# A change to a kernel

A Trainium2 kernel in Tile. Each change is traced through the code before it is run; then its result is given, and at the end why.

## The inputs

From the reference program:

~~~python
D_MODEL = 1024
BATCH = 1
SEQ = 512
DEPTH = 2
D_FF = 2816
EPS = 1e-6
N_EVEN = (DEPTH + 1) // 2
N_ODD = DEPTH // 2
GLA_HEADS = 4
GLA_VAL = D_MODEL // 2
GLA_DV = GLA_VAL // GLA_HEADS
GLA_DK = GLA_DV // 2
GLA_KEY = GLA_HEADS * GLA_DK
GLA_GATE_RANK = 16
GLA_TAU = 16.0
GLA_CHUNK = 64
POOL_WINDOWS = (2, 4, 8, 16)
POOL_GROUPS = 4
POOL_WIDTH = D_MODEL // 2
POOL_GDIM = POOL_WIDTH // POOL_GROUPS
IN0_WIDTH = 2 * GLA_KEY + 2 * GLA_VAL + GLA_GATE_RANK + POOL_WIDTH
NSA_HDIM = 64
NSA_HEADS = D_MODEL // NSA_HDIM
NSA_KV_GROUPS = 2
NSA_HPG = NSA_HEADS // NSA_KV_GROUPS
NSA_KV = NSA_KV_GROUPS * NSA_HDIM
CMP_BLOCK = 32
CMP_STRIDE = 16
CMP_HIDDEN = 256
SLC_BLOCK = 64
SLC_TOP = 16
WINDOW = 512
Q_BLOCK = 128
IN1_WIDTH = NSA_HEADS * NSA_HDIM + 6 * NSA_KV + 3 * NSA_HEADS
NEG = -1e30
FORCE = 1e4
kernel_name = "hybrid_gla_pool_nsa_macaron"
_first_inputs = setup_inputs
~~~

The reference program's inputs, by name, type and shape:

~~~text
x: float32 [1, 512, 1024]
norm_ffn1: float32 [2, 1024]
ffn1_wg: float32 [2, 1024, 2816]
ffn1_wu: float32 [2, 1024, 2816]
ffn1_wd: float32 [2, 2816, 1024]
norm_mix: float32 [2, 1024]
norm_ffn2: float32 [2, 1024]
ffn2_wg: float32 [2, 1024, 2816]
ffn2_wu: float32 [2, 1024, 2816]
ffn2_wd: float32 [2, 2816, 1024]
a_w_in: float32 [1, 1024, 2064]
a_gate_w2: float32 [1, 16, 256]
a_gate_b: float32 [1, 256]
a_gla_norm: float32 [1, 128]
a_pool_w: float32 [1, 4, 128, 128]
a_pool_scale: float32 [1, 512]
a_w_out: float32 [1, 1024, 1024]
c_w_in: float32 [1, 1024, 1840]
c_cmp_pe: float32 [1, 32, 64]
c_cmpk_w1: float32 [1, 2048, 256]
c_cmpk_w2: float32 [1, 256, 64]
c_cmpv_w1: float32 [1, 2048, 256]
c_cmpv_w2: float32 [1, 256, 64]
c_w_out: float32 [1, 1024, 1024]
final_norm: float32 [1024]
~~~

## The kernel

This version passes the check below. Parts that the changes do not touch are left out, as marked.

~~~python
from contextlib import ExitStack
import concourse.bass as bass
import concourse.tile as tile
from concourse import mybir
F32 = mybir.dt.float32
F32R = mybir.dt.float32r
BF = mybir.dt.bfloat16
U32 = mybir.dt.uint32
AF = mybir.ActivationFunctionType
OP = mybir.AluOpType
AX = mybir.AxisListType
PSUM = bass.MemoryType.PSUM
T = 512
D = 1024
F = 2816
KB = D // 128
FB = F // 128
PARTS = (8, 7, 7)
EPS = 1e-6
C_GATEB, C_GLAN, C_POOLS, C_VANY, C_ROWM, C_PE, C_W2, C_RC = 56, 58, 59, 63, 64, 66, 82, 338
N_VEC = 402
NRAW = 3
VPART = (0, 3, 6, 8)
def unit_shapes():
    out = []
    def ffn(j):
        f0 = 0
        for p, n in enumerate(PARTS):
            for f in range(f0, f0 + n):
                out.append((("g", j, f), 1024, True))
                out.append((("u", j, f), 1024, True))
            for d in range(KB):
                out.append((("d", j, p, d), n * 128, True))
            f0 += n
# ... lines 35 to 61 left out
def build(tc, a, stages=None):
    nc = tc.nc
    ctx = ExitStack()
    with ctx:
        _build(ctx, tc, nc, a, stages)
def _build(ctx, tc, nc, a, stages):
    if stages is None:
        stages = ("f0", "m0", "f1", "f2", "m1", "f3", "fin")
    pool = lambda name, bufs=1, **kw: tc.tile_pool(name=name, bufs=bufs, **kw)
    cst = ctx.enter_context(pool("cst"))
    res = ctx.enter_context(pool("res"))
    xp = ctx.enter_context(pool("xp", 8))
    wp = ctx.enter_context(pool("wp", 3))
    npl = ctx.enter_context(pool("npl", 1))
    ctx.enter_context(tc.manual_schedule())
    V, S, P, TE = nc.vector, nc.scalar, nc.gpsimd, nc.tensor
    f32 = lambda ap: ap.bitcast(F32)
    h = []
    for k in range(KB):
        t = res.tile([128, T], F32, name=f"h{k}")
        h.append(t)
    vec = cst.tile([128, N_VEC], F32, name="vec")
    ident = cst.tile([128, 128], F32, name="ident")
    ones = cst.tile([128, 128], F32, name="ones")
    mhalf = cst.tile([128, 4], F32, name="mhalf")
    V.memset(ones, 1.0)
    zero = cst.tile([128, 64], F32, name="zero")
    V.memset(zero, 0.0)
    V.memset(mhalf, -0.5)
    ones_r = cst.tile([128, 128], F32R, name="ones_r")
    V.tensor_copy(ones_r, ones)
    warm = cst.tile([1, 1], F32, name="warm")
    S.activation(warm, ones[0:1, 0:1], AF.Silu)
    units = [u for u in unit_shapes()]
    def used(key):
        if key[0] in ("g", "u", "d"):
            return f"f{key[1]}" in stages
        if key[0] in ("kc", "vc", "ks", "kw", "vsw", "w1", "qq", "co"):
            return "m1" in stages
        return "m0" in stages
    offs, off = [], 0
    for key, n, sp in units:
# ... lines 104 to 106 left out
    class Stream:
        def __init__(self):
            self.i = self.nd = self.ncv = 0
            self.pool_lo = False
            self.raw, self.hi, self.lo = {}, {}, {}
        def dma_parts(self, parts):
            key, n, sp = units[sel[0]]
            t = wp.tile([128, 1024], F32, name="wr", bufs=NRAW)
            src = bass.AP(tensor=a["wts"].tensor, offset=a["wts"].offset + offs[sel[0]], ap=[[n, 128], [1, n]])
            self.raw[0] = t
            self.nd = 1
            for c in range(parts):
                c = slice(n * c // parts, n * (c + 1) // parts)
                nc.sync.dma_start(t[:, c], src[:, c])
                yield
        def dma(self, upto):
            while self.nd < min(upto, len(sel)):
                j = self.nd
                if j >= NRAW:
                    o = j - NRAW
                    if o >= (self.ncv if units[sel[o]][2] else self.i):
                        return
                key, n, sp = units[sel[j]]
                t = wp.tile([128, 1024], F32, name="wr", bufs=NRAW)
                src = bass.AP(tensor=a["wts"].tensor, offset=a["wts"].offset + offs[sel[j]],
                              ap=[[n, 128], [1, n]])
                nc.sync.dma_start(t[:, :n], src)
                self.raw[j] = t
                self.nd += 1
        def half(self, c0, w=512):
            j = self.ncv
            if j >= len(sel):
                return
            key, n, sp = units[sel[j]]
            if c0 + w >= 1024:
                self.ncv += 1
            if sp and c0 < n:
                if c0 == 0:
                    self.hi[j] = wp.tile([128, 1024], F32R, name="wh")
                    self.lo[j] = wp.tile([128, 1024], F32R, name="wl")
                hi, lo, c = self.hi[j], self.lo[j], slice(c0, min(c0 + w, n))
                if key[0] == "gr":
                    q = hi[:, 0:384].rearrange("p (a b) -> p a b", b=48)
                    r = self.raw[j][:, 0:128].rearrange("p (a b) -> p a b", b=16)
                    S.activation(q[:, :, 0:16], r, AF.Copy)
                    S.activation(q[:, :, 16:32], zero[:, None, 0:16].to_broadcast([128, 8, 16]), AF.Copy)
                    V.tensor_sub(q[:, :, 32:48], r, f32(q[:, :, 0:16]))
                    return
                S.activation(hi[:, c], self.raw[j][:, c], AF.Copy)
                if self.pool_lo:
                    P.tensor_tensor(lo[:, c], self.raw[j][:, c], f32(hi[:, c]), op=OP.subtract)
                else:
                    V.tensor_sub(lo[:, c], self.raw[j][:, c], f32(hi[:, c]))
        def conv(self, upto):
            while self.ncv < min(upto, len(sel)):
                self.half(0)
                self.half(512)
        def next(self, *key):
            j = self.i
            assert units[sel[j]][0] == key, (units[sel[j]][0], key)
            self.i += 1
            self.dma(j + 1)
            self.conv(j + 1)
            return self.hi.pop(j, None), self.lo.pop(j, None), self.raw.pop(j)
        def pump(self, ahead=2):
            self.dma(self.i + ahead)
            self.conv(self.i + ahead)
            self.dma(self.i + 5)
    W = Stream()
    class Norm:
        def __init__(self, gi):
            self.gi = gi
            self.xh, self.xl = [None] * KB, [None] * KB
            self.ssum = npl.tile([128, T], F32, name="ssum")
            self.n = 0
        def split(self, k):
            g = vec[:, self.gi * 8 + k:self.gi * 8 + k + 1]
            xh = xp.tile([128, T], F32R, name="xh")
            xl = xp.tile([128, T], F32R, name="xl")
            S.activation(xh, h[k], AF.Copy, scale=g)
            V.scalar_tensor_tensor(xl, h[k], g, f32(xh), op0=OP.mult, op1=OP.subtract)
            self.xh[k], self.xl[k] = xh, xl
        def square(self, k, eng=P):
            if self.n == 0:
                S.activation(self.ssum, h[k], AF.Square)
            else:
                sq = npl.tile([128, T], F32, name="sq", bufs=2)
                S.activation(sq, h[k], AF.Square)
                eng.tensor_tensor(self.ssum, self.ssum, sq, op=OP.add)
            self.n += 1
        def add(self, k):
            self.split(k)
            self.square(k)
        def add_final(self, k, c):
            g = vec[:, self.gi * 8 + k:self.gi * 8 + k + 1]
            if k < KB - 1:
                self.square(k)
                S.activation(h[k], h[k], AF.Copy, scale=g)
                return
            if c.start == 0:
                self.last = npl.tile([128, T], F32, name="sq", bufs=2)
                self.hg = npl.tile([128, T], F32, name="rstd")
            S.activation(self.last[:, c], h[k][:, c], AF.Square)
            if c.stop == T:
                V.tensor_scalar(self.hg, h[k], g, None, op0=OP.mult)
        def finish1(self, ps):
            self.rcol = rms_cols(self.ssum, 1.0 / D, ps)
            self.dg = rms_diag(self.rcol)
        def finish2(self, ps):
            self.rstd = rms_rows(self.dg, ps, npl, "rstd", 1)
            return self.rstd
    def rms_cols(ssum, scale, ps):
        for i in range(4):
            TE.matmul(ps[:, i:i + 1], ssum[:, i * 128:(i + 1) * 128], ones[:, 0:1], start=True, stop=True)
        var = npl.tile([128, 4], F32, name="var", bufs=2)
        V.tensor_scalar(var, ps[:, 0:4], scale, EPS, op0=OP.mult, op1=OP.add)
        rc = npl.tile([128, 4], F32, name="rc", bufs=2)
        P.tensor_tensor(rc, var, mhalf, op=OP.pow)
        return rc
    def rms_diag(rc):
        hi = npl.tile([128, T], F32R, name="dgh")
        lo = npl.tile([128, T], F32R, name="dgl")
        dg = npl.tile([128, T], F32, name="sq", bufs=2)
        for i in range(4):
            V.tensor_scalar(dg[:, i * 128:(i + 1) * 128], ident, rc[:, i:i + 1], None, op0=OP.mult)
        S.activation(hi, dg, AF.Copy)
        V.tensor_sub(lo, dg, f32(hi))
        return hi, lo
    def rms_rows(dg, ps, pool_, name, bufs):
        TE.matmul(ps, ones_r, dg[0], start=True, stop=False)
        TE.matmul(ps, ones_r, dg[1], start=False, stop=True)
        t = pool_.tile([128, T], F32, name=name, bufs=bufs)
        S.activation(t, ps, AF.Copy)
        return t
    def mm3(out, wh, wl, xh, xl, first, last):
        TE.matmul(out, wh, xh, start=first, stop=False)
        TE.matmul(out, wh, xl, start=False, stop=False)
        TE.matmul(out, wl, xh, start=False, stop=last)
    def proj(out, w, nm, ncol=128, mid=None):
        hi, lo, _ = w
        for k in range(KB):
            if k == 6 and mid:
                mid()
            mm3(out, hi[:, k * ncol:(k + 1) * ncol], lo[:, k * ncol:(k + 1) * ncol],
                nm.xh[k], nm.xl[k], k == 0, k == KB - 1)
    def ffn(j, nm, nxt, split=True, first=False):
        with ExitStack() as c:
# ... lines 254 to 257 left out
            for p, n in enumerate(PARTS):
                ah, al = [], []
                wait = []
                def gate(pg):
                    t1 = wk.tile([128, T], F32, name="t1")
                    V.tensor_mul(t1, pg, nm.rstd)
                    sg = wk.tile([128, T], F32, name="sg")
                    S.activation(sg, t1, AF.Silu)
                    return sg
                def act(pu, sg):
                    t2 = wk.tile([128, T], F32, name="t2")
                    V.tensor_mul(t2, pu, nm.rstd)
                    av = wk.tile([128, T], F32, name="av")
                    V.tensor_mul(av, sg, t2)
                    ahi = ap_.tile([128, T], F32R, name="ahi")
                    alo = ap_.tile([128, T], F32R, name="alo")
                    S.activation(ahi, av, AF.Copy)
                    V.tensor_sub(alo, av, f32(ahi))
                    ah.append(ahi)
                    al.append(alo)
                def norm(step):
                    pn = ps.tile([128, T], F32, name="pn", bufs=1)
                    if step:
                        nm.finish2(pn)
                    else:
                        nm.finish1(pn)
                f1 = 1 if first else 0
                for f in range(f0, f0 + n):
                    pg = ps.tile([128, T], F32, name="pg")
# ... lines 287 to 291 left out
                    pu = ps.tile([128, T], F32, name="pu")
                    proj(pu, W.next("u", j, f), nm, mid=(lambda: norm(1)) if f == f1 else None)
                    wait.append((pg, pu, sg))
                    if f < f1:
# ... lines 296 to 298 left out
                        continue
                    for n_, (g_, u_, s_) in enumerate(wait):
                        s_ = s_ or gate(g_)
                        if n_ == 0:
# ... lines 303 to 306 left out
                for d in range(KB):
                    pd = ps.tile([128, T], F32, name="pd")
# ... lines 309 to 320 left out
    def mixer0(nm, nxt):
        with ExitStack() as c:
# ... lines 323 to 326 left out
            cmask = sb.tile([128, 128], F32, name="cmask")
            nc.sync.dma_start(cmask, a["gmask"])
            gw2 = sb.tile([48, 256], F32, name="gw2")
            nc.sync.dma_start(gw2, a["gw2"])
            one_c = sb.tile([128, 1], F32, name="one_c")
            V.memset(one_c, 1.0)
            smask = se.tile([128, T], F32, name="smask")
# ... lines 334 to 336 left out
            for i in range(4):
                t = sb.tile([128, T], F32, name=f"attT{i}")
                P.memset(t, 0.0)
                attT.append(t)
            def pj():
                return ps.tile([128, T], F32, name="pj", bufs=2)
            def at():
                return ps.tile([128, T], F32, name="at", bufs=2)
            pgr = ps.tile([128, T], F32, name="po", bufs=3)
# ... lines 346 to 357 left out
            grT = se.tile([48, T], F32, name="grT")
            V.tensor_mul(grT, pgr[0:48, :], rstd[0:48, :])
            kT, qT = [], []
            def evac(name, p, scale=None):
                t = se.tile([128, T], F32, name=name)
                if scale is None:
                    V.tensor_mul(t, p, rstd)
                else:
                    V.scalar_tensor_tensor(t, p, scale, rstd, op0=OP.mult, op1=OP.mult)
                return t
# ... lines 368 to 375 left out
            for b in range(2):
                pz = at()
                TE.matmul(pz, gw2[:, b * 128:(b + 1) * 128], grT, start=True, stop=True)
                z = sb.tile([128, T], F32, name="w", bufs=5)
                S.activation(z, pz, AF.Identity, bias=vec[:, C_GATEB + b:C_GATEB + b + 1])
                na = sb.tile([128, T], F32, name="w", bufs=5)
# ... lines 382 to 384 left out
            for b in range(2):
# ... lines 386 to 388 left out
                bt = se.tile([128, T], F32, name=f"bT{b}")
# ... lines 390 to 399 left out
            for b in range(2):
                e = sb.tile([128, T], F32, name="w", bufs=5)
                S.activation(e, bT[b], AF.Exp, scale=1.0 / 16)
                qd = sb.tile([128, T], F32, name=f"qd{b}")
                V.tensor_mul(qd, qT[b], e)
                e2 = sb.tile([128, T], F32, name="w", bufs=5)
                S.activation(e2, bT[b], AF.Exp, scale=-1.0 / 16)
                ki = sb.tile([128, T], F32, name=f"ki{b}")
                V.tensor_mul(ki, kT[b], e2)
                bv = bT[b].rearrange("p (c t) -> p c t", t=64)
                df = sb.tile([128, T], F32, name="w", bufs=5)
# ... lines 411 to 413 left out
                ke = se.tile([128, T], F32, name=f"ke{b}")
                V.tensor_mul(ke, kT[b], df)
                dc = sb.tile([128, 8], F32, name=f"dc{b}")
# ... lines 417 to 421 left out
            def att(hd):
                b, r = divmod(hd, 2)
                p = at()
                for tb in range(4):
                    s = slice(tb * 128, (tb + 1) * 128)
                    TE.matmul(p[:, s], kinv[b][r * 64:(r + 1) * 64, s], qdec[b][r * 64:(r + 1) * 64, s],
                              start=True, stop=True)
                V.copy_predicated(attT[hd].rearrange("p (c t) -> p c t", t=128),
                                  cmask.bitcast(U32)[:, None, :].to_broadcast([128, 4, 128]),
                                  p.rearrange("p (c t) -> p c t", t=128))
            vt = []
            pv = [ps.tile([128, T], F32, name="po", bufs=3) for _ in range(3)] + [pj()]
# ... lines 434 to 445 left out
            for tb in range(4):
                t = sb.tile([128, T], F32, name=f"vt{tb}")
# ... lines 448 to 450 left out
            def kend_t():
                for b in range(2):
                    p = at()
                    for tb in range(4):
                        TE.transpose(p[:, tb * 128:(tb + 1) * 128], kend[b][:, tb * 128:(tb + 1) * 128], ident)
                    t = sb.tile([128, T], F32, name=f"kt{b}")
                    S.activation(t, p, AF.Copy)
                    ketok.append(t)
# ... lines 459 to 461 left out
            pwr = sb.tile([128, 512], F32, name="w", bufs=5)
            nc.sync.dma_start(pwr, a["poolw"])
            pwh = sl.tile([128, 512], F32R, name="pwh")
            pwl = sl.tile([128, 512], F32R, name="pwl")
# ... lines 466 to 468 left out
            for i in range(2):
                t = sl.tile([128, 16 + T], F32, name=f"pp{i}")
                P.memset(t[:, :16], 0.0)
                pp.append(t)
            wsum = [sl.tile([128, 16 + T], F32, name=f"wsum{i}") for i in range(4)]
# ... lines 474 to 476 left out
            def gproj(i):
                p = pj()
                proj(p, W.next("gg", i), nm)
                t = sb.tile([128, T], F32, name="w", bufs=5)
                V.tensor_mul(t, p, rstd)
                sg[i] = sl.tile([128, T], F32, name="sg", bufs=2)
                S.activation(sg[i], t, AF.Silu)
                W.pump()
            mh, ml = [None] * KB, [None] * KB
            win = {}
            def pproj(i):
                p = pj()
                proj(p, W.next("p", i), nm)
                x = pp[i % 2]
                V.tensor_mul(x[:, 16:], p, rstd)
                src, step = x, 1
                for q in range(i + 1):
                    dst = wsum[2 + i % 2] if q == i else wsum[q % 2]
                    P.tensor_tensor(dst[:, 16:], src[:, 16:], src[:, 16 - step:16 - step + T], op=OP.add)
                    src, step = dst, step * 2
                win[i] = (x, src)
                W.pump()
            def pmean(i):
                x, src = win[i]
                t = sb.tile([128, T], F32, name="w", bufs=5)
                V.scalar_tensor_tensor(t, src[:, 16:], 1.0 / (2 << i), x[:, 16:], op0=OP.mult, op1=OP.subtract)
                t2 = sb.tile([128, 16], F32, name="pd2", bufs=2)
                V.tensor_mul(t2, src[:, 16:32], vec[:, C_RC + 16 * i:C_RC + 16 * i + 16])
                V.tensor_sub(t[:, :16], t2, x[:, 16:32])
                ph = sl.tile([128, T], F32R, name="ph")
                pl = sl.tile([128, T], F32R, name="pl")
                S.activation(ph, t, AF.Copy)
                V.tensor_sub(pl, t, f32(ph))
                win[i] = (ph, pl)
            def pmat(i):
                ph, pl = win[i]
                hi, lo = pwh, pwl
                po = pj()
                mm3(po, hi[:, i * 128:(i + 1) * 128], lo[:, i * 128:(i + 1) * 128], ph, pl, True, True)
                sc = vec[:, C_POOLS + i:C_POOLS + i + 1]
                mh[4 + i] = sl.tile([128, T], F32R, name=f"mh{4 + i}")
                ml[4 + i] = sl.tile([128, T], F32R, name=f"ml{4 + i}")
                S.activation(mh[4 + i], po, AF.Copy, scale=sc)
                V.scalar_tensor_tensor(ml[4 + i], po, sc, f32(mh[4 + i]), op0=OP.mult, op1=OP.subtract)
            st = []
            def states(b):
                s = sb.tile([128, 7, 128], F32, name=f"S{b}")
# ... lines 524 to 540 left out
            def o_head(hd):
                b, r = divmod(hd, 2)
                p = ps.tile([128, T], F32, name="po", bufs=3)
# ... lines 544 to 551 left out
                sq = sl.tile([128, T], F32, name="osq")
                S.activation(sq, p, AF.Square)
                og[hd] = (p, sq)
            def o_sum(hd):
                og[hd] += (rms_cols(og[hd][1], 1.0 / 128, at()),)
            def o_diag(hd):
                og[hd] += (rms_diag(og[hd][2]),)
            def o_norm(hd):
                r_ = rms_rows(og[hd][3], ps.tile([128, T], F32, name="pn", bufs=1), sb, "w", 5)
                V.tensor_mul(attT[hd], og[hd][0], r_)
            def o_gate(*hds):
                for hd in hds:
                    t = attT[hd]
                    V.scalar_tensor_tensor(t, t, vec[:, C_GLAN:C_GLAN + 1], sg[hd], op0=OP.mult, op1=OP.mult)
                    mh[hd] = sl.tile([128, T], F32R, name=f"mh{hd}")
                    ml[hd] = sl.tile([128, T], F32R, name=f"ml{hd}")
                    S.activation(mh[hd], t, AF.Copy)
                for hd in hds:
                    V.tensor_sub(ml[hd], attT[hd], f32(mh[hd]))
# ... lines 571 to 606 left out
            o_gate(3)
            def out(d, pd, w, ks_):
                hi, lo, _ = w
                for k in ks_:
                    mm3(pd, hi[:, k * 128:(k + 1) * 128], lo[:, k * 128:(k + 1) * 128], mh[k], ml[k], k == 7, k == 3)
            pds = [(pj(), W.next("ao", 0))]
            out(0, *pds[0], (7, 6, 5, 4, 0, 1, 2))
            W.pump()
            pds.append((pj(), W.next("ao", 1)))
            out(1, *pds[1], (7, 6, 5, 4, 0, 1, 2))
            for d in range(KB):
                if d < 2:
                    pd = pds[d][0]
                    out(d, *pds[d], (3,))
                else:
                    pd = pj()
                    out(d, pd, W.next("ao", d), (7, 6, 5, 4, 0, 1, 2, 3))
                V.tensor_add(h[d], pd, h[d])
                nxt.add(d)
                if d:
                    W.pump()
    def mixer1(nm, nxt):
        with ExitStack() as c:
            sb = c.enter_context(pool("m1s", 1, reuse_waits="tile"))
            kA, kB, VS, V3, KC, VC = {}, {}, {}, {}, {}, {}
            kcr, vcr = {}, {}
            gts = sb.tile([128, 4, 16, 3], F32, name="gts")
            identb = sb.tile([128, 128], BF, name="identb")
            V.tensor_copy(identb, ident)
            negb = sb.tile([128, 128], BF, name="negb")
            VSa = sb.tile([128, 4, 4, 192], F32R, name="VS")
            S.activation(VSa[:, :, :, 128:192].rearrange("p a b c -> p (a b) c"),
                         zero[:, None, :].to_broadcast([128, 16, 64]), AF.Copy)
            V3a = sb.tile([128, 4, 128], F32, name="V3")
            P.memset(V3a[:, :, 64:128], 0.0)
            for br in range(2):
                for g in range(2):
                    kA[br, g] = sb.tile([128, T], F32R, name=f"kA{br}{g}")
                    kB[br, g] = sb.tile([68, T], F32R, name=f"kB{br}{g}")
                    P.dma_start(kB[br, g][64:68, :], a["keyrows"])
                    VS[br, g], V3[br, g] = VSa[:, 2 * br + g], V3a[:, 2 * br + g]
            for g in range(2):
                KC[g] = sb.tile([128, 2, 32], F32, name=f"KC{g}")
                P.memset(KC[g], 0.0)
                for hh in range(2):
                    VC[g, hh] = sb.tile([128, 128], F32R, name=f"VC{g}{hh}")
            op_ = c.enter_context(pool("m1o", 1, reuse_waits="tile"))
            o = [op_.tile([128, T], F32, name=f"o{m}") for m in range(KB)]
            aq = c.enter_context(pool("m1u", 1, reuse_waits="tile"))
            qst, bias, qp = {}, {}, {}
            def qload(m):
                t = aq.tile([128, 4, 2, 32], F32, name="cb", bufs=2)
                nc.sync.dma_start(t, a["cbias"][m])
                bias[m] = t
                qb = []
                for hh in range(2):
                    b_ = aq.tile([68, T], F32R, name="qB", bufs=4)
                    P.dma_start(b_[64:68, :], a["qrows"][2 * m + hh])
                    qb.append(b_)
                qst[m] = [None, None, qb]
            def qproj(m, k, bank=None):
                if k == 0:
                    qp[m] = (bank or ps.tile([128, T], F32, name="X"), W.next("qq", m))
                p, (hi, lo, _) = qp[m]
                mm3(p, hi[:, k * 128:(k + 1) * 128], lo[:, k * 128:(k + 1) * 128], nm.xh[k], nm.xl[k],
                    k == 0, k == KB - 1)
            def qevac(m, step):
                if step == 0:
                    qf = aq.tile([128, T], F32, name="qf", bufs=2)
                    V.scalar_tensor_tensor(qf, qp.pop(m)[0], 0.125, nm.rstd, op0=OP.mult, op1=OP.mult)
                    qst[m][0], qst[m][1] = qf, []
                    return
                hh, step = divmod(step - 1, 3)
                r, r2 = slice(hh * 64, hh * 64 + 64), slice(64 - hh * 64, 128 - hh * 64)
                if step == 0:
                    qst[m][1].append(aq.tile([128, T], F32R, name="qA", bufs=3))
                    S.activation(qst[m][1][hh][r, :], qst[m][0][r, :], AF.Copy)
                    return
                t = qst[m][1][hh]
# ... lines 686 to 689 left out
                else:
                    S.activation(qst[m][2][hh][0:64, :], f32(t[r, :]), AF.Copy)
            pvs = {}
            def values(tb, part, bank=None):
                if part == 0:
                    pvs[tb] = bank or ps.tile([128, T], F32, name="O", bufs=2)
                p = pvs[tb]
                hi, lo, _ = vsw[part]
                for k in range(VPART[part], VPART[part + 1]):
                    c = slice((k - VPART[part]) * 304, (k - VPART[part] + 1) * 304)
                    xh, xl = nm.xh[k][:, tb * 128:(tb + 1) * 128], nm.xl[k][:, tb * 128:(tb + 1) * 128]
                    mm3(p[:, 0:304], xh, xl, hi[:, c], lo[:, c], k == 0, k == KB - 1)
            def values_out(tb):
                p, rc = pvs.pop(tb), rcol[:, tb:tb + 1]
                src = p[:, 0:256].rearrange("p (a b) -> p a b", b=64)
                S.activation(VSa[:, :, tb, 64:128], src, AF.Copy, scale=rc)
                S.activation(gts[:, tb].rearrange("p b c -> p (b c)"), p[:, 256:304], AF.Tanh,
                             scale=rhalf[:, tb:tb + 1])
                if tb == 3:
                    S.activation(V3a[:, :, 0:64], src, AF.Copy, scale=rc)
                V.scalar_tensor_tensor(VSa[:, :, tb, 0:64], src, rc, f32(VSa[:, :, tb, 64:128]),
                                       op0=OP.mult, op1=OP.subtract)
            with ExitStack() as c2:
                s2 = c2.enter_context(pool("m1t", 1, reuse_waits="tile"))
                ps = c2.enter_context(pool("m1p", 2, space=PSUM, reuse_waits="tile"))
                neg = s2.tile([128, 128], F32, name="neg")
                nc.sync.dma_start(neg, a["neg"])
                R, Z = {}, {}
                def pj():
                    return ps.tile([128, T], F32, name="pj", bufs=4)
                def pn():
                    return ps.tile([128, T], F32, name="pn", bufs=2)
                def relay(nmx, p):
                    r = s2.tile([128, 2, 32, 8], F32, name="R" + nmx)
                    for par in range(2):
                        for g in range(2):
                            view = lambda x: x[g * 64:(g + 1) * 64, :].rearrange(
                                "p (n r two) -> p n r two", r=8, two=2)[:, :, :, par]
                            V.tensor_mul(r[par * 64:(par + 1) * 64, g], view(p), view(rstd))
                    R[nmx] = r
                def windows(nmx):
                    z = s2.tile([128, 16, 2, 31], F32, name="Z" + nmx)
                    for s in range(2):
                        V.tensor_add(z[:, 8 * s:8 * s + 8],
                                     R[nmx][:, :, s:s + 31, :].rearrange("p g n r -> p r g n"),
                                     vec[:, C_PE + 8 * s:C_PE + 8 * s + 8][:, :, None, None]
                                     .to_broadcast([128, 8, 2, 31]))
                    Z[nmx] = z
                pn0 = pn()
                pkc = pj()
                proj(pkc, W.next("kc"), nm)
                nm.finish1(pn0)
                W.pump()
                pvc = pj()
                proj(pvc, W.next("vc"), nm)
                rstd = nm.finish2(pn())
                rcol = nm.rcol
                rhalf = s2.tile([128, 4], F32, name="rhalf")
# ... lines 748 to 750 left out
                V.tensor_copy(negb, neg)
                W.pump()
                relay("v", pvc)
                windows("v")
                def keys(br, key):
                    p = pj()
                    proj(p, W.next(key), nm)
                    W.pump(3)
                    kf = s2.tile([128, T], F32, name="kf", bufs=2)
                    V.tensor_mul(kf, p, rstd)
                    k2 = s2.tile([64, T], F32, name="k2", bufs=2)
# ... lines 762 to 768 left out
                def hidden(wi, nmx, i0):
                    if i0 == 0:
                        hbank[wi] = pn()
                    ph = hbank[wi]
                    for i in range(i0, i0 + 2):
                        _, _, raw = W.next("w1", wi, i)
                        for q in range(4):
                            kt = 4 * i + q
                            TE.matmul(ph[0:62, 0:256], Z[nmx][:, kt].rearrange("p a b -> p (a b)"),
                                      raw[:, q * 256:(q + 1) * 256], start=kt == 0, stop=kt == 15)
                        W.pump()
                def gelu(wi):
                    ph = hbank[wi]
                    x = s2.tile([62, 256], F32, name="gx", bufs=2)
                    V.tensor_copy(x, ph[0:62, 0:256])
                    u = aq.tile([62, 256], F32, name="gu", bufs=2)
                    V.tensor_mul(u, x, x)
                    V.tensor_scalar(u, u, 0.044715, 1.0, op0=OP.mult, op1=OP.add)
                    V.tensor_mul(u, u, x)
                    S.activation(u, u, AF.Tanh, scale=0.7978845608028654)
                    V.tensor_scalar(u, u, 1.0, 0.5, op0=OP.add, op1=OP.mult)
                    V.tensor_mul(u, u, x)
                    hid.append(u)
# ... lines 792 to 797 left out
                for k in range(KB):
                    qproj(0, k, bank)
                W.pump()
                gelu(0)
                for e in range(4):
# ... lines 803 to 805 left out
                for part in range(3):
                    vsw.append(W.next("vsw", part))
                    for tb in (3, 2, 1, 0) if part else range(4):
                        if part == 0:
# ... lines 810 to 814 left out
                    if part < 2:
                        W.pump()
                    if part == 0:
                        hidden(1, "v", 2)
                        for e in range(4, 7):
                            qevac(0, e)
                        gelu(1)
                V.tensor_scalar(gts, gts, 0.5, 0.5, op0=OP.mult, op1=OP.add)
                V.tensor_scalar(gts[:, 0, :, 0], gts[:, 0, :, 0], vec[:, C_VANY:C_VANY + 1], None, op0=OP.mult)
                warm = s2.tile([1, 1], F32, name="warm")
                S.activation(warm, zero[0:1, 0:1], AF.Exp)
            hk = aq.tile([128, 2, 64], F32, name="hk")
            hv = aq.tile([128, 2, 2, 4, 32], F32, name="hv")
            P.memset(hv, 0.0)
            def cmp_weights(i):
                pk = ps.tile([128, T], F32, name="T", bufs=2)
# ... lines 831 to 843 left out
                if i == 0:
# ... lines 845 to 850 left out
                    for g in range(2):
                        S.activation(KC[g][64:128, 1, 0:31], pk[0:64, g * 31:(g + 1) * 31], AF.Copy)
                    return
                g = i - 1
# ... lines 855 to 859 left out
                for hh in range(2):
                    S.activation(VC[g, hh][:, 0:64], pk[:, 0:64], AF.Copy, scale=rm[hh])
                for hh in range(2):
                    V.scalar_tensor_tensor(VC[g, hh][:, 64:128], pk[:, 0:64], rm[hh], f32(VC[g, hh][:, 0:64]),
# ... lines 864 to 867 left out
            OFF = (0, 128, 384, 768)
            JX = ((0, 1), (2,), (3,))
            Pt, St, Sb, PT, ob = {}, {}, {}, {}, {}
            def scores(u, x):
                m, hh, br = u
                g = m // 4
                qa, qb = qst[m][1][hh], qst[m][2][hh]
                bk = ps.tile([128, T], F32, name="S", bufs=3)
                def half(w, keys, start, stop):
                    for j in JX[x]:
                        c0 = 256 if j == 1 else 0
                        n = max(256, 128 * (j + 1))
                        TE.matmul(bk[:, c0:c0 + n], w[:, j * 128:(j + 1) * 128], keys[:, 0:n],
                                  start=start and j != 1, stop=stop, skip_group_check=True)
                        Sb[u, j] = bk[:, c0:c0 + (j + 1) * 128]
                half(qa, kA[br, g], True, False)
                if x == 0:
                    d_ = bk.rearrange("p (a b) -> p a b", b=128)[:, 0:4:3, :]
                    TE.matmul(d_, identb, negb[:, None, :].to_broadcast([128, 2, 128]), start=False, stop=False,
                              skip_group_check=True)
                else:
                    j = JX[x][0]
                    TE.matmul(bk[:, j * 128:(j + 1) * 128], identb, negb, start=False, stop=False,
                              skip_group_check=True)
                half(qb, kB[br, g], False, True)
            def rowmax(u, x):
                if x == 0:
                    St[u] = at_.tile([128, 16], F32, name="st", bufs=3)
                    Pt[u] = at_.tile([128, 1280], F32, name="P", bufs=3)
                for j in JX[x]:
                    V.tensor_reduce(St[u][:, j:j + 1], Sb[u, j], axis=AX.X, op=OP.max, negate=True)
            def exps(u, x):
                st = St[u]
                for j in JX[x]:
                    S.activation(Pt[u][:, OFF[j]:OFF[j] + 128 * (j + 1)], Sb.pop((u, j)), AF.Exp,
                                 bias=st[:, j:j + 1], accum_out=st[:, 4 + j:5 + j])
            def weigh(u):
                m, hh, br = u
                st, pt = St.pop(u), Pt[u]
                V.reciprocal(st[:, 8:12], st[:, 4:8])
                V.tensor_mul(st[:, 12:16], st[:, 8:12], gts[:, :, 2 * m + hh, 1 + br])
                for j in range(4):
                    x = pt[:, OFF[j]:OFF[j] + 128 * (j + 1)]
                    P.tensor_scalar(x, x, st[:, 12 + j:13 + j], 1.0, op0=OP.mult, op1=OP.mult)
            KX = ((0,), (1, 3), (2,))
            def transposes(u, x):
                pt = Pt[u]
                bk = ps.tile([128, T], F32, name="T", bufs=2)
                c0 = 0
                for kb in KX[x]:
                    for j in range(kb, 4):
                        TE.transpose(bk[:, c0:c0 + 128], pt[:, OFF[j] + kb * 128:OFF[j] + (kb + 1) * 128], ident)
                        c0 += 128
                PT[u, x] = bk
                if x == 2:
                    del Pt[u]
            def his(u, x):
                bk = PT[u, x]
                n = (512, 384, 256)[x]
                hi = at_.tile([128, n], F32R, name=f"PTh{x}")
                lo = at_.tile([128, n], F32R, name=f"PTl{x}")
                S.activation(hi, bk[:, 0:n], AF.Copy)
                p3 = None
                if x == 1:
                    p3 = at_.tile([128, 128], F32, name="PT3")
                    S.activation(p3, bk[:, 384:512], AF.Copy)
                PT[u, x] = (hi, lo, p3, bk[:, 0:n])
            def lows(u, x):
                hi, lo, _, src = PT[u, x]
                V.tensor_sub(lo, src, f32(hi))
            def pv(u, x):
                m, hh, br = u
                g = m // 4
                hi, lo, p3, _ = PT.pop((u, x))
                if br == 0 and x == 0:
                    ob[m, hh] = ps.tile([128, T], F32, name="O", bufs=2)
                bk = ob[m, hh]
                vs = VS[br, g]
                kb = (0, 1, 2)[x]
                q0 = kb * 128
                TE.matmul(bk[:, q0:512], vs[:, kb, 0:128], hi, start=(br == 0 and kb == 0), stop=False,
                          skip_group_check=True)
                TE.matmul(bk[:, q0:512], vs[:, kb, 64:192], lo, start=False, stop=False, skip_group_check=True)
                if x == 1:
                    TE.matmul(bk[:, 384:512], V3[br, g], p3, start=False, stop=False, skip_group_check=True)
            cm = {}
            def cmp_step(m, step):
                if step == 0:
                    p = ps.tile([128, T], F32, name="S", bufs=3)
                    for j in range(4):
                        TE.matmul(p[:, j * 64:(j + 1) * 64], qst[m][0][:, j * 128:(j + 1) * 128],
                                  KC[m // 4].rearrange("p a b -> p (a b)"), start=True, stop=True)
                    e = at_.tile([128, 8, 32], F32, name="ce", bufs=2)
                    st = at_.tile([128, 3, 8], F32, name="cst", bufs=2)
                    cm[m] = (e, st)
                    V.tensor_add(e, p[:, 0:256].rearrange("p (a b) -> p a b", b=32),
                                 bias[m].rearrange("p a h b -> p (a h) b"))
                elif step == 1:
                    e, st = cm[m]
                    V.tensor_reduce(st[:, 0], e, axis=AX.X, op=OP.max)
                    V.tensor_sub(e, e, st[:, 0][:, :, None].to_broadcast([128, 8, 32]))
                    S.activation(e, e, AF.Exp)
                elif step == 2:
                    e, st = cm[m]
                    V.tensor_reduce(st[:, 1], e, axis=AX.X, op=OP.add)
                    V.reciprocal(st[:, 2], st[:, 1])
                    V.tensor_mul(st[:, 1].rearrange("p (a b) -> p a b", b=2),
                                 st[:, 2].rearrange("p (a b) -> p a b", b=2), gts[:, :, 2 * m:2 * m + 2, 0])
                    P.tensor_tensor(e, e, st[:, 1][:, :, None].to_broadcast([128, 8, 32]), op=OP.mult)
                elif step == 3:
                    e, st = cm[m]
                    p = ps.tile([128, T], F32, name="S", bufs=3)
                    for j in range(4):
                        TE.transpose(p[0:64, j * 128:(j + 1) * 128],
                                     e[:, 2 * j:2 * j + 2].rearrange("p a b -> p (a b)"), ident)
                    cm[m] = p
                else:
                    p = cm[m]
                    t = at_.tile([128, T], F32R, name="PC")
                    S.activation(t[0:64, :], p[0:64, :], AF.Copy)
                    V.tensor_sub(t[64:128, :], p[0:64, :], f32(t[0:64, :]))
                    cm[m] = t
            oq = {}
            def out_head(m, hh, step):
                bk = ob[m, hh]
                if step == 0:
                    TE.matmul(bk, VC[m // 4, hh], cm[m], start=False, stop=True, skip_group_check=True)
                elif step == 1:
                    oq[m, hh] = at_.tile([64, T], F32, name="ox")
                    S.activation(oq[m, hh], bk[64:128, :], AF.Copy)
                else:
                    V.tensor_add(o[m][hh * 64:(hh + 1) * 64, :], bk[0:64, :], oq[m, hh])
            U = [(m, hh, br) for m in range(KB) for hh in range(2) for br in range(2)]
            NU = len(U)
            W.pool_lo = True
            at_t = lambda t: (U[t // 3], t % 3) if 0 <= t < 3 * NU else None
            QEV = ({8: 0, 9: 1, 10: 2, 12: 3, 14: 4, 16: 6, 17: 5}, {11: 0, 12: 1, 13: 2, 14: 3, 16: 4, 17: 6, 18: 5})
            CMP = {5: 0, 6: 1, 8: 2, 11: 3, 12: 4}
            for t in range(-3, 3 * NU + 11):
                m1, k2 = divmod(t + 3, 12)
                m1 += 1
                if at_t(t):
# ... lines 1010 to 1042 left out
                        cmp_step(m - d, CMP[k3 + 12 * d])
                if at_t(t - 1) and at_t(t - 1)[1] == 2:
                    weigh(at_t(t - 1)[0])
                if 0 <= m < KB - 1:
                    if k3 == (4 if m else 6):
                        W.dma(W.i + 2)
                        W.half(0)
                    if k3 == (7 if m else 8):
                        W.half(512)
                        W.dma(W.i + 5)
            W.pool_lo = False
            W.pump()
            att_.close()
            sp = c.enter_context(pool("m1x", 1, reuse_waits="tile"))
            oh, ol = [], []
            for m in range(KB):
                a_ = sp.tile([128, T], F32R, name=f"oh{m}")
                b_ = sp.tile([128, T], F32R, name=f"ol{m}")
                S.activation(a_, o[m], AF.Copy)
                V.tensor_sub(b_, o[m], f32(a_))
                oh.append(a_)
                ol.append(b_)
            for d in range(KB):
                pd = ps.tile([128, T], F32, name="T", bufs=2)
                hi, lo, _ = W.next("co", d)
                for k in range(KB):
                    mm3(pd, hi[:, k * 128:(k + 1) * 128], lo[:, k * 128:(k + 1) * 128], oh[k], ol[k],
                        k == 0, k == KB - 1)
                V.tensor_add(h[d], pd, h[d])
                nxt.add(d)
                W.pump()
    gains = {"f0": 0, "f1": 4, "m0": 2, "m1": 3, "f2": 1, "f3": 5, "fin": 6}
    nc.sync.dma_start(vec[:, 0:56], a["vec"][:, 0:56])
    first = W.dma_parts(4)
    for k in range(KB):
        nc.sync.dma_start(h[k], a["xt"][k])
        if k % 2 == 0:
            next(first, None)
    next(first, None)
    nc.gpsimd.dma_start(ident, a["ident"])
    nc.gpsimd.dma_start(vec[:, 56:N_VEC], a["vec"][:, 56:N_VEC])
    W.dma(3)
    nm = Norm(gains[stages[0]])
    for k in range(KB):
        if stages[0] != "fin":
            nm.split(k)
        if k % 2 == 0:
            W.half(128 * k, 256)
    W.pump()
    for k in range(4 if stages[0][0] == "f" else KB):
        nm.square(k, V)
    for i, s in enumerate(stages):
        if s == "fin":
            with ExitStack() as c:
                ps = c.enter_context(pool("zp", 8, space=PSUM, reuse_waits="tile"))
                ob_ = c.enter_context(pool("zo", 1, reuse_waits="tile"))
                bank = [ps.tile([128, T], F32, name="o") for _ in range(8)]
                bank[1], bank[6] = bank[6], bank[1]
                p = bank[7]
                def sums(x, first):
                    for tb in range(4):
                        TE.matmul(p[:, tb:tb + 1], x[:, tb * 128:(tb + 1) * 128], ones[:, 0:1],
                                  start=first and tb == 0, stop=not first, skip_group_check=True)
                def trans(k, tbs=range(4)):
                    for tb in tbs:
                        c0 = k % 4 * 128
                        TE.transpose(bank[tb + k // 4 * 4][:, c0:c0 + 128], h[k][:, tb * 128:(tb + 1) * 128], ident)
# ... lines 1110 to 1112 left out
                trans(1)
                sums(nm.last, False)
                for k in range(2, 4):
                    trans(k)
                var = npl.tile([128, 4], F32, name="var", bufs=2)
                V.tensor_scalar(var, p[:, 0:4], 1.0 / D, EPS, op0=OP.mult, op1=OP.add)
                rc = npl.tile([128, 4], F32, name="rc", bufs=2)
                P.tensor_tensor(rc, var, mhalf, op=OP.pow)
# ... lines 1121 to 1124 left out
                for n in range(8):
                    t = ob_.tile([128, T], F32, name=f"ot{n}")
                    for c0, c1 in ((0, 256), (256, T)) if n == 0 else ((0, T),):
                        if n % 2:
                            V.tensor_scalar(t[:, c0:c1], bank[n][:, c0:c1], rc[:, n % 4:n % 4 + 1], None, op0=OP.mult)
                        else:
                            S.activation(t[:, c0:c1], bank[n][:, c0:c1], AF.Copy, scale=rc[:, n % 4:n % 4 + 1])
                        (nc.scalar if n % 2 else nc.sync).dma_start(
                            a["out"][n % 4 * 128:(n % 4 + 1) * 128, n // 4 * 512 + c0:n // 4 * 512 + c1], t[:, c0:c1])
            break
        last = i == len(stages) - 1
        nxt = Norm(gains[stages[i + 1]] if not last else 0)
        sp = last or stages[i + 1] != "fin"
        if s[0] == "f":
            ffn(int(s[1]), nm, nxt, sp, i == 0)
        elif s == "m0":
            mixer0(nm, nxt)
        else:
            mixer1(nm, nxt)
        nm = nxt
        if last:
            out = a["out"].rearrange("(k a) d -> k (a d)", k=KB).rearrange("k (p t) -> k p t", t=T)
            for k in range(KB):
                nc.sync.dma_start(out[k], h[k])
def layout(i):
    import numpy as np
    A = lambda n: np.asarray(i[n])
# ... lines 1152 to 1155 left out
    ffw = [(A(f"ffn{1 + (j % 2)}_wg")[j // 2], A(f"ffn{1 + (j % 2)}_wu")[j // 2], A(f"ffn{1 + (j % 2)}_wd")[j // 2])
           for j in range(4)]
    fs = [sum(PARTS[:p]) for p in range(len(PARTS))]
    wout, cout = A("a_w_out")[0], A("c_w_out")[0]
    w1 = [A("c_cmpk_w1")[0], A("c_cmpv_w1")[0]]
    for key, n, sp in unit_shapes():
        t = key[0]
        if t in ("g", "u"):
# ... lines 1164 to 1216 left out
    slopes = np.array([2.0 ** (-8.0 * (k + 1) / 16) for k in range(16)], dtype=f).reshape(8, 2).T.reshape(16)
    def split(v):
        b = v.astype(f).view(np.uint32)
        hi = (b & np.uint32(0xFFFFF000)).view(f)
        return hi, v.astype(f) - hi
    qrows = np.zeros((16, 4, T), f)
    for n in range(16):
        hi, lo = split(-slopes[n] * t.astype(f))
# ... lines 1225 to 1240 left out
def kernel(**inputs):
# ... lines 1242 to 1246 left out
    for name, v in layout(inputs).items():
        v = np.ascontiguousarray(v)
        arrays[f"in_{name}_dram"] = v
        args[name] = nc.dram_tensor(f"in_{name}_dram", v.shape, mybir.dt.from_np(v.dtype), kind="ExternalInput").ap()
    args["out"] = nc.dram_tensor("out_0_dram", (T, D), F32, kind="ExternalOutput").ap()
# ... lines 1252 to 1257 left out
~~~

## The check

Each version is built for the chip and then run in the instruction-level simulator with its race detector on. The run must end, and the outputs must be finite and agree with the reference within bounds. A version can fail by a data race, a semaphore race, a deadlock, NaN or inf, wrong values, a read of memory that it has not written, or a refusal by the build. The simulator fills memory that was never written with NaN and refuses most reads of bytes that still belong to an earlier tile. Tile gives a tile its slot at its first write; tiles of one tag take their slots in the order in which the code first writes them, while other ready work may be reordered; a deadlock over slots is found when the kernel is built. The race detector takes semaphore waits and drains, with what follows from them, as order. Queue order serves between TensorE's matmuls and transposes, except in the row-tile case below; on another engine it does not order a compute instruction's write after an earlier compute instruction's read, whatever the distance. It also counts as data races, when nothing orders them, two engines on one PSUM bank and 32-partition quadrant, reads included; two matmuls from different row tiles of one tiling mode into one bank and quadrant; and two Pool instructions in which different Q7 cores both read or both write the same 16 partitions, the cores being counted from each operand's start partition. A wait on an engine's compute instruction covers its earlier compute instructions. Most reads of SBUF or PSUM bytes last written under another tensor's name are refused, padding included.

## Change 1, to the kernel above

~~~diff
--- before.py
+++ after.py
@@ -660,7 +660,7 @@
                 bias[m] = t
                 qb = []
                 for hh in range(2):
-                    b_ = aq.tile([68, T], F32R, name="qB", bufs=4)
+                    b_ = aq.tile([128, T], F32R, name="qB", bufs=4)
                     P.dma_start(b_[64:68, :], a["qrows"][2 * m + hh])
                     qb.append(b_)
                 qst[m] = [None, None, qb]
@@ -889,7 +889,7 @@
                     j = JX[x][0]
                     TE.matmul(bk[:, j * 128:(j + 1) * 128], identb, negb, start=False, stop=False,
                               skip_group_check=True)
-                half(qb, kB[br, g], False, True)
+                half(qb[0:68, :], kB[br, g], False, True)
             def rowmax(u, x):
                 if x == 0:
                     St[u] = at_.tile([128, 16], F32, name="st", bufs=3)
@@ -1003,6 +1003,27 @@
             at_t = lambda t: (U[t // 3], t % 3) if 0 <= t < 3 * NU else None
             QEV = ({8: 0, 9: 1, 10: 2, 12: 3, 14: 4, 16: 6, 17: 5}, {11: 0, 12: 1, 13: 2, 14: 3, 16: 4, 17: 6, 18: 5})
             CMP = {5: 0, 6: 1, 8: 2, 11: 3, 12: 4}
+            oh, ol, pds = {}, {}, {}
+            def osplit(m, pool_, tags):
+                oh[m], ol[m] = (pool_.tile([128, T], F32R, name=n_, bufs=b_) for n_, b_ in tags)
+                S.activation(oh[m], o[m], AF.Copy)
+                V.tensor_sub(ol[m], o[m], f32(oh[m]))
+            def oproj(d, k0, k1):
+                if d not in pds:
+                    pds[d] = (ps.tile([128, T], F32, name="T" if d > 2 else "S" if d else "X",
+                                      bufs=2 if d > 2 else 3 if d else 1), W.next("co", d))
+                pd, (hi, lo, _) = pds[d]
+                for k in range(k0, k1):
+                    mm3(pd, hi[:, k * 128:(k + 1) * 128], lo[:, k * 128:(k + 1) * 128], oh[k], ol[k],
+                        k == 0, k == KB - 1)
+            FILL = [(78 + 3 * m, osplit, m, xp, (("xh", 8), ("xl", 8))) for m in range(4)]
+            FILL += [(92, osplit, 4, aq, (("qA", 3), ("qB", 4))), (95, osplit, 5, aq, (("qA", 3), ("qB", 4))),
+                     (98, osplit, 6, aq, (("qA", 3), ("qB", 4)))]
+            FILL += [(80, W.half, 0), (83, W.half, 512), (86, W.half, 0), (89, W.half, 512)]
+            FILL += [(88 + 2 * k, oproj, 0, k, k + 1) for k in range(4)]
+            FILL += [(97 + k, oproj, 0, 4 + k, 5 + k) for k in range(3)]
+            FILL += [(97 + k, oproj, 1, 2 * k, 2 * k + 2) for k in range(3)] + [(100, oproj, 1, 6, 7)]
+            FILL += [(101 + k, oproj, 2, 2 * k, 2 * k + 2) for k in range(3)] + [(104, oproj, 2, 6, 7)]
             for t in range(-3, 3 * NU + 11):
                 m1, k2 = divmod(t + 3, 12)
                 m1 += 1
@@ -1043,6 +1064,9 @@
                         cmp_step(m - d, CMP[k3 + 12 * d])
                 if at_t(t - 1) and at_t(t - 1)[1] == 2:
                     weigh(at_t(t - 1)[0])
+                for st_ in range(len(FILL)):
+                    if FILL[st_][0] == t:
+                        FILL[st_][1](*FILL[st_][2:])
                 if 0 <= m < KB - 1:
                     if k3 == (4 if m else 6):
                         W.dma(W.i + 2)
@@ -1051,26 +1075,18 @@
                         W.half(512)
                         W.dma(W.i + 5)
             W.pool_lo = False
-            W.pump()
             att_.close()
             sp = c.enter_context(pool("m1x", 1, reuse_waits="tile"))
-            oh, ol = [], []
-            for m in range(KB):
-                a_ = sp.tile([128, T], F32R, name=f"oh{m}")
-                b_ = sp.tile([128, T], F32R, name=f"ol{m}")
-                S.activation(a_, o[m], AF.Copy)
-                V.tensor_sub(b_, o[m], f32(a_))
-                oh.append(a_)
-                ol.append(b_)
+            osplit(KB - 1, sp, (("oh", 1), ("ol", 1)))
             for d in range(KB):
-                pd = ps.tile([128, T], F32, name="T", bufs=2)
-                hi, lo, _ = W.next("co", d)
-                for k in range(KB):
-                    mm3(pd, hi[:, k * 128:(k + 1) * 128], lo[:, k * 128:(k + 1) * 128], oh[k], ol[k],
-                        k == 0, k == KB - 1)
-                V.tensor_add(h[d], pd, h[d])
-                nxt.add(d)
-                W.pump()
+                oproj(d, 0 if d > 2 else KB - 1, KB)
+                V.tensor_add(h[d], pds.pop(d)[0], h[d])
+                if d < 4:
+                    nxt.split(d)
+                nxt.square(d)
+                W.pump(min(d + 1, 2))
+            for d in range(4, KB):
+                nxt.split(d)
     gains = {"f0": 0, "f1": 4, "m0": 2, "m1": 3, "f2": 1, "f3": 5, "fin": 6}
     nc.sync.dma_start(vec[:, 0:56], a["vec"][:, 0:56])
     first = W.dma_parts(4)
~~~

### Trace

1. The hunks in order.
- `qload`: the `"qB"` tile grows from `[68, T]` to `[128, T]`, tag `qB`, 4 slots.
- `scores`: the second `half` gets `qb[0:68, :]`.
- New `osplit`, `oproj` and the `FILL` list. SBUF tags `xh`/`xl` (8 slots each), `qA` (3) and `qB` (4). PSUM tags `X` (1), `S` (3) and `T` (2). Stream units `co` 0 to 2.
- A loop over `FILL` runs after `weigh` and before the `W.dma`/`W.half` lines.
- After the loop, `W.pump()` and the sixteen `oh`/`ol` tiles go. One `osplit(7, sp, ...)` stays. The tail calls `oproj`, defers splits 4 to 7 and pumps `min(d + 1, 2)`.

2. The `qB` tile. Bytes per partition stay 512 × 4 = 2048, so the slot size is unchanged. Rows 64:68 come from `P.dma_start(b_[64:68, :], ...)` and rows 0:64, in the printed branch, from `S.activation(qst[m][2][hh][0:64, :], ...)`. Does anything read rows 68:128? The matmul takes `qb[0:68, :]` and then `w[:, j * 128:...]`, so K = 68 against `kB`, which is `[68, T]`. The unwritten rows are never read under this name. When the tag is used for `ol`, `V.tensor_sub(ol[m], ...)` writes all 128 rows before any matmul.

3. Time scale. `3 * NU` = 96 and `at_t(t)` gives unit t // 3. Head pair m has scores at t = 12m to 12m + 11, taking `scores` at `at_t(t)`. The lines between are left out. For m = 7, hh = 0 ends at t = 89 and hh = 1 at t = 95. `m1 = (t + 3) // 12 + 1` is 7 for t = 69 to 80, the window of `qproj(7, k)`. The first `QEV` table read against `k2` puts `qevac(7, 0)` at t = 77, its first `qA` at 78 and its second at 83.

4. Do `xh`/`xl` slots come free for `osplit(0..3)` at t = 78, 81, 84 and 87? All eight slots hold `nm.xh`, whose last readers are `qproj(7, k)`. At 78 only one slot is needed, that of `nm.xh[0]`, and k = 0 is first in a window that opens at 69 and must finish by the evacuation at 77. From 81 on all eight are free. The exact k schedule is in left-out lines, but a projection ending by 77 cannot leave k = 0 to 78 or later.

5. `qA`. Allocations 13 and 14 belong to m = 6, and 15 and 16 to m = 7. `oh[4]` at 92 needs slot 14, last scored at t = 83. `oh[5]` at 95 needs slot 15, last scored at 89. `oh[6]` at 98 needs slot 16, last scored at 95. `qB`: `ol[4..6]` take 13, 14 and 15, last read at 77, 83 and 89. Each release's readers precede the new write in the program, so no cycle over slots forms. `cmp_step` reads `qst[m][0]`, tag `qf`, which is not recycled here.

6. Is `o[m]` complete when split? The loop ends at t = 106 and the last m = 7 unit starts at 93 to 95, so `out_head` of pair m lies at most 11 steps past 12m + 11. That bounds o[3] at 58, o[4] at 70, o[5] at 82 and o[6] at 94. The splits come at 87, 92, 95 and 98. o[7] is split after the loop.

7. Weight stream. Before the loop `qq` 1 is converted. The pair at m = 0 (k3 = 6, 8) then makes `qq` 2, and the pair at m = 6 (t = 76, 79) makes `co` 0. `FILL` adds `W.half(0)` at 80 and `W.half(512)` at 83 for `co` 1, then 86 and 89 for `co` 2. With ci the index of `co` 0, `W.dma(W.i + 5)` at 79 sees `ncv` = ci + 1 and loads j while j - 3 < ci + 1, so up to `co` 3. Raw `co` 1 and 2 exist when converted, with no `KeyError`. In `wh`/`wl` (3 slots), `co` 1 follows `qq` 6 and `co` 2 follows `qq` 7, read by 80 at the latest. Both are free.

8. `oproj` trips. `co` 0: k = 0..3 at 88, 90, 92, 94, with `oh` 0..3 from 78..87. k = 4, 5, 6 come at 97, 98, 99, with `oh` from 92, 95, 98. `co` 1: 0–1 at 97, 2–3 at 98, 4–5 at 99, 6 at 100. `co` 2: 101, 102, 103, 104. The first `W.next` calls occur in order 0, 1, 2, satisfying its assert. `start` is true only at k = 0 and `stop` only at 7, so each sum is complete, with k = 7 added after the loop. At t = 98 `osplit` 6 stands before the `oproj` entries.

9. PSUM. `X` at 88 follows `qevac(7, 0)` at 77, and no `qq` 8 exists. `S` at 97: prior allocations are scores 94, scores 95 and `cmp_step` 3 at 95. The third back is scores 94. Does its `exps` come before? In the steady loop `cmp_step` 0 takes an extra `S` slot at t = 89, so scores at 90 already need `exps` of 88 to be issued. A lag that short covers 94 by 97. `pds[2]` at 101 takes the next slot, and nothing takes `S` later, since `cmp_step` 4 at 96 only reads. `T` is used only for d > 2, after the last transposes. Each open group owns a whole bank, so another group's `start` cannot clear its bits; the Trainium skill's PSUM page limits a clear to the bank and quadrants written.

10. Tail. d = 0 runs `oproj(0, 7, 8)`, then the add, then `W.pump(1)`: `W.i` = ci + 3, which converts `co` 3 into `co` 0's slot, whose last reader is issued. d = 1 pumps 2, and `co` 4 takes `co` 1's slot. Pumping 2 at d = 0 would have demanded `co` 1's slot early, and `min(d + 1, 2)` avoids that. d = 2 converts nothing new. d = 3 consumes `co` 3 and `co` 5 takes `co` 2's slot. The removed pump before the tail would have needed a fourth slot, so its absence fits.

11. `nxt.split(0..3)` needs four `xh`/`xl` slots while `oh` 0..3 hold four and the old `nm.xh[4..7]` are finished: 8 exactly. Splits 4..7 come after `oproj(7)`, which frees the rest. `nxt.square(d)` runs for all eight, so `ssum` is complete and `self.n` reaches 8.

12. Legality. `osplit` reads SBUF `o[m]` and writes F32R on ScalarE, then VectorE subtracts with operands all starting at partition 0. The quadrant hazard on the skill's VectorE page needs different start quadrants, so it does not apply. GpSimd touches no PSUM in the new code. Space shrinks, since sixteen `m1x` tiles become two. The generator in `osplit` unpacks two items for two targets.

13. Weighing. No printed line gives a fault. The riskiest access is `osplit(0)` at t = 78 taking a slot of `nm.xh`, last read by `qproj(7)`; `m1, k2 = divmod(t + 3, 12)` with `QEV` entry `8: 0` bounds that projection by 77 and places k = 0 well before. The left-out schedule lines leave a small risk of a slot deadlock. The forecast is a pass.

Verdict before the run: it passes the check (chance of passing: 86 in 100).

### Result

The version passed the check.

## Why change 1 passed

A near version deadlocked:

~~~text
DeadlockException: Deadlock detected!
Tile wr_12606 (needed by I-12607, InstDMACopy from kernel.py::133) is waiting for a slot of tag 'wr' (without tag= or offset=, a tile's tag is its name) of pool 'wp' (bufs=3); all of that tag's slots are held by wr_12001, wr_12590, wr_12604.
Tile wh_12592 (needed by I-12594, InstActivation from kernel.py::155) is waiting for a slot of tag 'wh' (without tag= or offset=, a tile's tag is its name) of pool 'wp' (bufs=3); all of that tag's slots are held by wh_11910, wh_12027, wh_12187.
If the tiles on a line above must be live at the same time, raise bufs= for their tag or give some of them another tag.
[cut]
~~~

From that version to this one:

~~~diff
--- before.py
+++ after.py
@@ -1076,5 +1076,4 @@
                         W.dma(W.i + 5)
             W.pool_lo = False
-            W.pump()
             att_.close()
             sp = c.enter_context(pool("m1x", 1, reuse_waits="tile"))
@@ -1086,5 +1085,5 @@
                     nxt.split(d)
                 nxt.square(d)
-                W.pump()
+                W.pump(min(d + 1, 2))
             for d in range(4, KB):
                 nxt.split(d)
~~~

The place most easily broken is the three-slot `wh`/`wl` ring. After the loop, `co` 0, 1 and 2 have all been fetched, but `oproj(d, 0 if d > 2 else KB - 1, KB)` still has to read each for k = 7, so all three slots are live.

In the near version, `W.pump()` before `att_.close()` runs `conv(self.i + 2)`, which asks for `co` 3 and `co` 4 before any of those reads. The message fits: `wh_12592` waits while `wh_11910`, `wh_12027` and `wh_12187` hold the tag, very likely `co` 0 to 2. The `wr` line likely follows from it: `wr_12001` (`co` 3) stays unconverted, so `wr_12606` (`co` 6) gets no slot.

This version drops that pump. `W.pump(min(d + 1, 2))` converts only `co` 3 at d = 0, into `co` 0's slot after its last read, and `co` 4 at d = 1, after `co` 1's. A full pump at d = 0 would want `co` 1's slot before its k = 7 read. Whether that alone deadlocks is not shown: by then `osplit(KB - 1, ...)` has already been issued, so `co` 1's last matmuls do not wait on an `oh` tile whose write stands behind the conversion, as they do in the near version. At d = 2 nothing new is converted, and at d = 3 `co` 5 takes `co` 2's slot.

The rule comes from the code's slot counts and the message.

On a chip. No chip run of this version is shown, and a pass in the simulator leaves that open.

The trace in hindsight. The forecast was right. Step 10 decided it: it counts the ring through d = 3 and says the removed pump "would have needed a fourth slot", which the near version's message bears out. Step 13 still names `osplit(0)` at t = 78 as the riskiest access, while the run that failed failed in the weight ring of step 10.

Steps 3, 4, 7 and 9 rest partly on left-out lines: when `qevac` and `qproj` are called, what `m` and `k3` are, and the lag of `exps`. The pass settles the doubts on slot deadlock, which is found when the kernel is built, and, for the simulator only, on whether `o[m]` is complete when split.

To carry over. When a change fetches several weight units early but leaves each one's last product for later, count the live slots at every prefetch. Each conversion must come after the last read of the unit whose slot it takes, when that read waits on a tile whose write stands behind the conversion.
